# A change to a kernel

A Trainium2 kernel in Tile. Each change is traced through the code before it is run; then its result is given, and at the end why.

## The inputs

From the reference program:

~~~python
D_MODEL = 1024
BATCH = 1
SEQ = 256
DEPTH = 1
RET_HEADS = 4
RET_DK = 256
RET_DV = 512
RET_CHUNK = 128
RET_QK_W = RET_HEADS * RET_DK
RET_V_W = RET_HEADS * RET_DV
ATT_GROUPS = ((128, 1), (512, 4), (2048, 16))
N_ATT_GROUPS = len(ATT_GROUPS)
ATT_HEADS_PER_GROUP = 4
ATT_HEAD_DIM = 128
ATT_GROUP_W = ATT_HEADS_PER_GROUP * ATT_HEAD_DIM
N_ATT_HEADS = N_ATT_GROUPS * ATT_HEADS_PER_GROUP
REL_BUCKETS = 32
REL_MAX_DIST = 2048
D_FF = 4 * D_MODEL
N_BRANCHES = 2
RMS_EPS = 1e-6
GN_EPS = 1e-5
ROPE_BASE = 10000.0
IN_SIZES = ([RET_QK_W, RET_QK_W, RET_V_W, RET_V_W]
            + [ATT_GROUP_W] * (3 * N_ATT_GROUPS)
            + [D_MODEL] * N_BRANCHES)
IN_COLS = sum(IN_SIZES)
IN_OFFSETS = [sum(IN_SIZES[:i + 1]) for i in range(len(IN_SIZES) - 1)]
DEPTH_2 = 2
MLA_HEADS = 8
MLA_NOPE = 64
MLA_ROPE = 32
MLA_V = 64
MLA_Q_RANK = 256
MLA_KV_RANK = 128
Q_BLOCK = 128
POS_MAX_OFFSET = 4096
MLSTM_HEADS = 4
MLSTM_DH = 64
MLSTM_CHUNK = 64
M_INIT = -1e30
TOP_K = 2
def setup_inputs(seed=0):
    out = dict(first_inputs(seed))
    for name, value in second_inputs(seed + 1).items():
        if name != "x":
            out[name + "_2"] = value
    return out
def setup_inputs(seed=0):
    import zlib
    import numpy as np
    out = dict(_drawn_inputs(seed))
    spreads = {}
    factors = {'norm1_g': 3.435,
     'ret_gn_g': 5.767,
     'ret_gn_b': 5.675,
     'norm2_g': 2.747,
     'mla_q_norm_2': 8.0,
     'mla_kv_norm_2': 8.0,
     'mlstm_norm_2': 8.0,
     'ssd_conv_b_2': 8.0,
     'ssd_d_2': 8.0,
     'ssd_norm_2': 6.902,
     'router_group_b_2': 8.0,
     'router_expert_b_2': 7.161}
    for name, (base, spread) in spreads.items():
        noise = np.random.default_rng([zlib.crc32(name.encode()), seed]).standard_normal(out[name].shape)
        drawn = base * np.exp(spread * noise) if base else spread * noise
        out[name] = __import__('jax').numpy.asarray(drawn.astype(out[name].dtype))
    for name, factor in factors.items():
        out[name] = (out[name] * factor).astype(out[name].dtype)
    return out
~~~

## The kernel

This version passes the check below. Parts that the changes do not touch are left out, as marked.

~~~python
import itertools
import math
from contextlib import ExitStack, nullcontext
import numpy as np
import concourse.bass as bass
import concourse.tile as tile
from concourse import mybir
F32 = mybir.dt.float32
F32R = mybir.dt.float32r
I32 = mybir.dt.int32
AF = mybir.ActivationFunctionType
OP = mybir.AluOpType
AX = mybir.AxisListType
PSUM = bass.MemoryType.PSUM
DRAM = bass.MemoryType.DRAM
D = 1024
T = 256
KB = D // 128
# ... lines 19 to 23 left out
def host_constants():
# ... lines 25 to 48 left out
    sq = [
        (s == c), np.ones((128, 128)), (s <= c), (s >= c), (s < c), (s == 127 - c),
# ... lines 51 to 66 left out
class Kern:
    BANKS = {"mm": "X", "acc": "X", "A": "A", "y": "A", "B": "B", "gu": "B"}
    def __init__(self, tc, ctx, I, out):
        self.tc, self.nc, self.I, self.out = tc, tc.nc, I, out
        self.ctx = ctx
        self.cp = ctx.enter_context(tc.tile_pool(name="cp", bufs=1))
        self.ring = ctx.enter_context(tc.tile_pool(name="ring", bufs=3))
        self.xp = ctx.enter_context(tc.tile_pool(name="xp", bufs=2))
# ... lines 75 to 79 left out
    def psum(self, on=True):
        if self.pst is not None:
# ... lines 82 to 87 left out
    def ps(self, *shape, tag="sm"):
        tag = next(self.turns) if tag == "sm" else self.BANKS[tag]
        return self.pp.tile(list(shape), F32, name=self.nm("ps"), tag=tag, bufs=4 if tag == "X" else 2)
    def nm(self, s):
        self.n += 1
        return f"{s}_{self.n}"
    def small(self, *shape, tag="s", bufs=None, dt=F32):
        bufs = bufs or (16 if tag in ("s1", "s2", "s4") else 8)
        return self.sm.tile(list(shape), dt, name=self.nm(tag), tag=tag, bufs=bufs)
# ... lines 97 to 103 left out
    def wsplit(self, raw, pool=None, wtag="w", bufs=None):
# ... lines 105 to 111 left out
        with ExitStack() as c:
            for i in self.gate or ():
                c.enter_context(self.tc.issue_after(i.ins))
            self.nc.scalar.activation(hv, raw, AF.Copy)
            self.nc.vector.tensor_sub(lv, raw, hv)
        return hv, lv
    def wchunks(self, w, k0, k1, cols, free=None, **own):
        n = sum(c[1] for c in cols)
        step = CH // n
        for kb in range(k0, k1, step):
            m = min(step, k1 - kb)
# ... lines 123 to 126 left out
            self.gate = self.mark if free is not None and (kb - k0) // step >= free else None
# ... lines 128 to 136 left out
    def proj_nat(self, xT, w, cols, k0=0, k1=KB, tag="mm", apart=False, free=None):
        n = sum(c[1] for c in cols)
        acc = [self.ps(128, 512, tag=tag) for _ in range(2)]
        def run(kb, h, l, t):
            ts = slice(t * 128, t * 128 + 128)
            self.mm3(acc[t][:, :n], (xT[0][:, kb, ts], xT[1][:, kb, ts]), (h, l), kb == k0, kb == k1 - 1)
        chunks = self.wchunks(w, k0, k1, cols, free)
# ... lines 144 to 153 left out
    def proj_tr(self, xT, w, cols, k0=0, k1=KB, xk0=None, tag="mm", **own):
        n = sum(c[1] for c in cols)
        xk0 = k0 if xk0 is None else xk0
        nb = n // 128
        acc = [self.ps(128, 2, 256, tag=tag) for _ in range((nb + 1) // 2)]
        for kb, h, l in self.wchunks(w, k0, k1, cols, **own):
            kx = xk0 + kb - k0
            for b in range(nb):
                bs = slice(b * 128, b * 128 + 128)
                self.mm3(acc[b // 2][:, b % 2, :], (h[:, bs], l[:, bs]), (xT[0][:, kx, :], xT[1][:, kx, :]),
                         kb == k0 and b % 2 == 0, kb == k1 - 1 and (b % 2 == 1 or b == nb - 1))
        return acc
    def proj_wide(self, xT, w, kbs, acc, xk0=0, first=True, last=True, hold=0, after=None):
        held = []
# ... lines 168 to 170 left out
        for i, kb in enumerate(kbs):
            h, l = self.wsplit(self.wraw([(w[kb * 128 : kb * 128 + 128, 0:D].unsqueeze(1), 0)], 1, D))
# ... lines 173 to 184 left out
    def held_wide(self, xT, w, kbs, acc):
        held = [self.wsplit(self.wraw([(w[kb * 128 : kb * 128 + 128, 0:D].unsqueeze(1), 0)], 1, D)) for kb in kbs]
# ... lines 187 to 199 left out
    def split_to(self, hi, lo, src):
        return self.nc.scalar.activation(hi, src, AF.Copy), self.nc.vector.tensor_sub(lo, src, hi)
    def transposed(self, x, t, xT, tag="sm"):
        ts = slice(t * 128, t * 128 + 128)
        for b in range(0, KB, 4):
            p = self.ps(128, 4, 128, tag=tag)
            for j in range(4):
                self.nc.tensor.transpose(p[:, j], x[:, t, (b + j) * 128 : (b + j) * 128 + 128], self.ident)
# ... lines 208 to 210 left out
    def new_T(self, name):
        return [self.xp.tile([128, KB, 256], F32R, name=self.nm(name), tag="xt", bufs=2) for _ in range(2)]
    def new_x(self, name):
        return self.xp.tile([128, 2, D], F32, name=self.nm(name), tag="xn", bufs=2)
    def row(self, pool, ap, n, tag):
        t = pool.tile([128, n], F32, name=self.nm(tag), tag=tag, bufs=1)
        self.nc.scalar.dma_start(t, bass.AP(tensor=ap.tensor, offset=ap.offset, ap=[[0, 128], [1, n]]))
        return t
    def setup(self):
        nc, I = self.nc, self.I
# ... lines 221 to 223 left out
        self.ident, self.ones, self.tri, self.triB, self.stri, self.flip = (v(i) for i in range(6))
        self.mbF, self.mbB = v(6, 2), v(7, 2)
        self.p1 = self.cp.tile([128, 80], F32, name="p1")
# ... lines 227 to 232 left out
        nc.gpsimd.memset(self.mean[:, 0:1], -1.0 / D)
        nc.gpsimd.memset(self.mean[:, 1:2], -1.0 / (32 * D))
# ... lines 235 to 241 left out
    def load_cols(self, dst, src, n, tag="sm"):
        nc = self.nc
        r = self.ring.tile([128, CH], F32, name=self.nm("raw"), tag="raw", bufs=RAW_BUFS)[:, :128]
        nc.sync.dma_start(r[:n], src)
        p = self.ps(128, 512)
        nc.tensor.transpose(p[:, :n], r[:n], self.ident[:n, :n])
        nc.vector.tensor_copy(dst, p[:, :n])
    def first(self, done):
        nc, I, tc = self.nc, self.I, self.tc
        V, S, G, PE, SY = nc.vector, nc.scalar, nc.gpsimd, nc.tensor, nc.sync
# ... lines 252 to 259 left out
        p1 = self.p1
        sc = self.cp.tile([128, 8], F32, name="silu_c")
        th = self.small(128, 8, tag="s8")
        S.activation(th, c_t, AF.Tanh, scale=0.5)
        V.tensor_scalar(th, th, 1.0, 0.5, op0=OP.add, op1=OP.mult)
        V.tensor_mul(sc, th, c_t)
        rp = ExitStack()
        pa = rp.enter_context(tc.tile_pool(name="pa", bufs=1))
# ... lines 268 to 271 left out
        def ada_acc(cols, n, own, pe=None):
            wv = w_ada.rearrange("(p k) n -> p k n", k=8)
            acc = phase.tile([128, 512], F32, name=self.nm("ada"), tag="ada", bufs=2)[:, :n]
            step = CH // n
            for k0 in range(0, 8, step):
                parts, o = [], 0
                for src, width in cols:
                    parts.append((wv[:, k0 : k0 + step, src : src + width], o))
                    o += width
                raw = self.wraw(parts, step, n, pool=phase, tag="araw", bufs=ADA_BUFS if phase is pr else 2)
                if pe:
                    pe(raw, k0)
                for k in range(step):
                    if pe and k0 + k >= 8 - ADA_PE:
                        continue
                    if k0 + k == 0:
                        V.tensor_scalar(acc, raw[:, k, :], sc[:, 0:1], None, op0=OP.mult)
                    else:
                        V.scalar_tensor_tensor(acc, raw[:, k, :], sc[:, k0 + k : k0 + k + 1], acc, op0=OP.mult, op1=OP.add)
            return acc
        mod = self.cp.tile([128, 32], F32, name="mod")
        def ada_cols(which, kb, n, own):
            base = which * 3 * D
            p = self.ps(128, 512)
            def rest(raw, k0):
                for k in range(max(k0, 8 - ADA_PE), k0 + raw.shape[1]):
                    for j in range(2 * n):
                        PE.matmul(p[:, j : j + 1], raw[:, k - k0, j * 128 : j * 128 + 128], sc[:, k : k + 1], start=k == 8 - ADA_PE and j == 0, stop=False)
            acc = ada_acc([(base + kb * 128, n * 128), (base + D + kb * 128, n * 128)], 2 * n * 128, own, None if own else rest)
            for j in range(2 * n):
                PE.matmul(p[:, j : j + 1], acc[:, j * 128 : j * 128 + 128], self.ones[:, 0:1], start=(own or ADA_PE == 0) and j == 0, stop=j == 2 * n - 1)
            o = which * 16 + kb
            V.tensor_add(mod[:, o : o + n], p[:, 0:n], p1[:, o : o + n])
            for j in range(n):
                V.tensor_scalar(mod[:, o + 8 + j : o + 9 + j], p[:, n + j : n + j + 1], p1[:, o + 8 + j : o + 9 + j],
                                p1[:, 32 + which * 8 + kb + j : 33 + which * 8 + kb + j], op0=OP.add, op1=OP.mult)
        gd = self.dp.tile([2, D], F32, name="gate_rows")
        def ada_row(which, j):
            base = (2 + 3 * which) * D + j * 512
# ... lines 311 to 314 left out
            PE.matmul(p[:1], self.ones[:, 0:1], acc, start=True, stop=True)
# ... lines 316 to 320 left out
        def stats(x, t, junk, ssq, rstd):
# ... lines 322 to 325 left out
            self.rsqrt(rstd[:, t : t + 1], ssq[:, t : t + 1], 1.0 / D, 1e-6)
        hT = self.new_T("h1T")
# ... lines 328 to 330 left out
        for t in range(2):
            stats(x, t, xn, ssq, rstd)
            S.activation(xn[:, t], x[:, t], AF.Copy, scale=rstd[:, t : t + 1])
            for b in range(0, KB, 4):
                p = self.ps(128, 4, 128)
                for j in range(4):
                    PE.transpose(p[:, j], xn[:, t, (b + j) * 128 : (b + j) * 128 + 128], self.ident)
                if b:
                    V.tensor_copy(xT[:, b : b + 4, t * 128 : t * 128 + 128], p)
                else:
                    S.activation(xT[:, b : b + 4, t * 128 : t * 128 + 128], p, AF.Copy)
        self.load_cols(p1, I["p1"], 80)
        V.tensor_scalar(p1[:, 8:16], p1[:, 8:16], 1.0, None, op0=OP.add)
        V.tensor_scalar(p1[:, 24:32], p1[:, 24:32], 1.0, None, op0=OP.add)
        V.tensor_scalar(p1[:, 48:80], p1[:, 48:80], 0.5, None, op0=OP.mult)
        a_q = [self.ps(128, 2, 256, tag="mm") for _ in range(2)]
        a_k = [self.ps(128, 2, 256, tag="mm") for _ in range(2)]
        a_v = [self.ps(128, 512) for _ in range(2)]
        ada_cols(0, 0, 1, False)
        for kb in range(KB):
# ... lines 351 to 354 left out
            self.split_to(hT[0][:, kb, :], hT[1][:, kb, :], tmp)
# ... lines 356 to 358 left out
            xr = (hT[0][:, kb, :], hT[1][:, kb, :])
# ... lines 360 to 363 left out
            for t in range(2):
                ts = slice(t * 128, t * 128 + 128)
                self.mm3(a_v[t], (hT[0][:, kb, ts], hT[1][:, kb, ts]), (hv[:, 0], lv[:, 0]), kb == 0, kb == KB - 1)
# ... lines 367 to 381 left out
        def vcopy(acc, pool, tag):
            v = pool.tile([128, 2, 512], F32, name=self.nm(tag), tag=tag)
            S.activation(v[:, 0], acc[0], AF.Copy)
            S.activation(v[:, 1], acc[1], AF.Copy)
            return v
        def ret_out(rT, k0):
            for c in range(2):
                acc = self.proj_tr(rT, I["w_ret_out"], [(c * 512, 512)], k0, k0 + 8, xk0=0)
                for j in range(2):
                    dst = retT[:, c * 4 + 2 * j : c * 4 + 2 * j + 2]
                    if k0 == 0:
                        S.activation(dst, acc[j], AF.Copy)
# ... lines 394 to 396 left out
        for h in range(RET_H):
            if h == 2:
                a_q = self.proj_tr(hT, w_in, [(512, 512)])
                a_k = self.proj_tr(hT, w_in, [(1024 + 512, 512)])
# ... lines 401 to 405 left out
            if h:
                a_v = self.proj_nat(hT, w_in, [(2048 + h * 512, 512)])
# ... lines 408 to 417 left out
            a_g = self.proj_tr(hT, w_in, [(4096 + h * 512, 512)])
# ... lines 419 to 425 left out
            if h % 2 == 0:
                rT = [pr.tile([128, KB, 256], F32R, name=self.nm("rT"), tag="rT") for _ in range(2)]
            o = [self.ps(128, 512) for _ in range(2)]
# ... lines 429 to 442 left out
            for j in range(2):
                p = self.ps(128, 2, 256)
                for b in range(2):
                    blk = 2 * j + b
                    for t in range(2):
                        PE.transpose(p[:, b, t * 128 : t * 128 + 128], y[:, t, blk * 128 : blk * 128 + 128], self.ident)
                for b in range(2):
                    ch = h * 4 + 2 * j + b
                    S.activation(r[:, 2 * j + b], p[:, b], AF.Identity, bias=p1[:, 64 + ch : 65 + ch], scale=p1[:, 48 + ch : 49 + ch])
# ... lines 452 to 478 left out
        for g in range(ATT_G):
# ... lines 480 to 483 left out
            a = self.proj_tr(hT, w_in, [(base, 512)])
            qT = pt.tile([128, 4, 256], F32, name=self.nm("qT"), tag="qT")
            for j in range(2):
                S.activation(qT[:, 2 * j : 2 * j + 2].rearrange("p b (t i) -> p (b t) i", i=128), backwards(a[j].rearrange("p b (t i) -> p (b t) i", i=128)),
                             AF.Copy, scale=ATT_D ** -0.5)
            a = self.proj_tr(hT, w_in, [(base + 512, 512)])
            kT = pt.tile([128, 4, 256], F32, name=self.nm("kT"), tag="kT")
            for j in range(2):
                S.activation(kT[:, 2 * j : 2 * j + 2], a[j], AF.Copy)
            v = vcopy(self.proj_nat(hT, w_in, [(base + 1024, 512)]), pt, "av")
# ... lines 494 to 497 left out
            for h in range(4):
# ... lines 499 to 508 left out
                for j in range(3):
                    PE.transpose(p[:, j * 128 : j * 128 + 128], s[:, j * 128 : j * 128 + 128], self.ident)
                e = pt.tile([128, 384], F32, name=self.nm("e"), tag="e", bufs=1)
                S.activation(e, p[:, :384], AF.Copy)
# ... lines 513 to 521 left out
            for _ in range(2 if g else 1):
# ... lines 523 to 527 left out
        for gate in range(2):
            for c in range(2):
                a = self.proj_tr(hT, w_in, [(6144 + 4608 + gate * D + c * 512, 512)])
# ... lines 531 to 541 left out
        W = [self.small(128, 4, 2, tag="s8") for _ in range(3)]
# ... lines 543 to 554 left out
        for g in range(3):
            V.tensor_mul(W[g], W[g], tot)
            for t in range(2):
                for h in range(4):
                    hs = slice(h * 128, h * 128 + 128)
                    if g == 0:
                        S.activation(att[:, t, hs], o_all[0][:, t, hs], AF.Copy, scale=W[g][:, h, t : t + 1])
# ... lines 562 to 571 left out
        for c in range(2):
            a = self.proj_tr(attT, I["w_att_out"], [(c * 512, 512)], 0, 4)
            for j in range(2):
# ... lines 575 to 577 left out
                S.activation(retT[:, bs], retT[:, bs], AF.Copy, scale=0.5)
# ... lines 579 to 582 left out
        pm = pm_.enter_context(tc.tile_pool(name="pm", bufs=2))
        g1 = self.row(pm, gd[0:1], D, "g1")
        g2 = self.row(pm, gd[1:2], D, "g2")
        gf = self.row(pm, I["norm_f_g"], D, "gf")
        x1 = self.new_x("x1")
        h2T = self.new_T("h2T")
        junk = pm.tile([128, 2, D], F32, name="junk", bufs=1)
        acc = [[self.ps(128, 512, tag="mm") for _ in range(2)] for _ in range(2)]
        def residual(dst, src, acc, gate, t, ms):
            for c in range(2):
# ... lines 593 to 596 left out
                S.activation(junk[:, t, cs], dst[:, t, cs], AF.Square, scale=D ** -0.5, accum_out=ms[:, c : c + 1])
        def rms(rstd, ms):
            t = self.small(128, 1, tag="s1")
            G.tensor_scalar(t, ms[:, 0:1], ms[:, 1:2], 1e-6, op0=OP.add, op1=OP.add)
            G.tensor_tensor(rstd, t, self.mhalf[:, 0:1], op=OP.pow)
        def second_norm(t):
            ms, rstd = self.small(128, 2, tag="s2"), self.small(128, 1, tag="s1")
            residual(x1, x, acc, g1, t, ms)
            rms(rstd, ms)
            ts = slice(t * 128, t * 128 + 128)
            for b in range(0, KB, 4):
                cs = slice(b * 128, b * 128 + 512)
                S.activation(junk[:, t, cs], x1[:, t, cs], AF.Copy, scale=rstd)
                p = self.ps(128, 4, 128)
                tmp = pm.tile([128, 4, 128], F32, name=self.nm("ht"), tag="ht")
                for j in range(4):
                    kb = b + j
                    PE.transpose(p[:, j], junk[:, t, kb * 128 : kb * 128 + 128], self.ident)
# ... lines 615 to 623 left out
        acc = [[self.ps(128, 512) for _ in range(2)] for _ in range(2)]
        nf = D_FF // 512
        def ff1(f):
            a = self.proj_tr(h2T, I["w_ff1"], [(f * 512, 512)], **(dict(pool=pm, wtag="f", bufs=4) if f == 0 else {}))
            hh = [pm.tile([128, 4, 256], F32R, name=self.nm("ffh"), tag=f"ffh{i}") for i in range(2)]
            for j in range(2):
# ... lines 630 to 632 left out
                self.split_to(hh[0][:, 2 * j : 2 * j + 2], hh[1][:, 2 * j : 2 * j + 2], r)
            return hh
        x2 = self.new_x("x2")
        def final(t):
            ms, rstd = self.small(128, 2, tag="s2"), self.small(128, 1, tag="s1")
# ... lines 638 to 643 left out
        def ff2(f, hh):
            self.proj_wide(hh, I["w_ff2"], list(range(f * 4, f * 4 + 4)), acc, xk0=f * 4, first=f == 0, last=f == nf - 1,
# ... lines 646 to 654 left out
    def second_setup(self):
        nc, I = self.nc, self.I
        V, S, G, SY = nc.vector, nc.scalar, nc.gpsimd, nc.sync
# ... lines 658 to 676 left out
        V.tensor_scalar(kk, kk, big, None, op0=OP.subtract)
# ... lines 678 to 696 left out
        for l in range(2):
# ... lines 698 to 701 left out
            for kb in range(KB):
                self.nc.tensor.matmul(p, self.ones, self.gw[:, l, kb], start=kb == 0, stop=kb == KB - 1)
# ... lines 704 to 706 left out
        V.tensor_add(self.sel, self.ident[:48, 0:16], self.ident[:48, 32:48])
        self.count = pc.tile([128, 1], F32, name="count")
        V.memset(self.count, 0.0)
    def residual2(self, r, t, c, x, acc, sums, nm, _):
        V = self.nc.vector
# ... lines 712 to 716 left out
    def squares(self, r, t, c, acc, _, nm, ssq):
        self.nc.scalar.activation(acc, r[:, t, c * 512 : c * 512 + 512], AF.Square, scale=1.0 / 32, bias=nm[:, 1:2], accum_out=ssq[:, c : c + 1])
    def deviation(self, ssq):
        G = self.nc.gpsimd
        rs, u = self.small(128, 1, tag="s1"), self.small(128, 1, tag="s1")
# ... lines 722 to 724 left out
    def sums(self):
        return tuple(self.small(128, 2, tag="s2") for _ in range(3))
    def normalize(self, r, t, x, acc, rows):
        V = self.nc.vector
# ... lines 729 to 734 left out
        nm, rs = sums[1], self.deviation(sums[2])
# ... lines 736 to 740 left out
    def layer(self, l, x, xT, rounds, track, done):
        nc, I, tc = self.nc, self.I, self.tc
        V, S, G, PE, SY = nc.vector, nc.scalar, nc.gpsimd, nc.tensor, nc.sync
# ... lines 744 to 746 left out
        pa = st_.enter_context(tc.tile_pool(name=f"mix{self.nm('')}", bufs=2))
# ... lines 748 to 760 left out
        for t in range(2):
            V.tensor_scalar(cn[:, t, 0:256], a[t][:, 0:256], rst[:, t, 0:1], None, op0=OP.mult)
            V.tensor_scalar(cn[:, t, 256:384], a[t][:, 256:384], rst[:, t, 1:2], None, op0=OP.mult)
            S.activation(qn[:, t, 8, 64:96], a[t][:, 384:416], AF.Copy)
# ... lines 765 to 778 left out
        for b in range(3):
            p = self.ps(128, 2, 256, tag="A")
            for t in range(2):
                PE.transpose(p[:, 0, t * 128 : t * 128 + 128], cn[:, t, b * 128 : b * 128 + 128], self.ident)
            tmp = pa.tile([128, 256], F32, name=self.nm("g"), tag="th")
            S.activation(tmp, p[:, 0], AF.Copy, scale=p2[:, b : b + 1])
# ... lines 785 to 789 left out
        S.activation(e, e, AF.Exp, scale=-1.0)
        V.tensor_scalar(z, e, 2.0, None, op0=OP.add)
# ... lines 792 to 797 left out
        V.scalar_tensor_tensor(e, e, 1.0, z, op0=OP.add, op1=OP.mult)
        V.tensor_scalar(e, e, 2.0, None, op0=OP.mult)
        sp = pa.tile([128, 2, 16], F32, name=self.nm("sp"), tag="sp", bufs=1)
        V.scalar_tensor_tensor(sp, v16, 0.0, e, op0=OP.max, op1=OP.add)
# ... lines 802 to 808 left out
        p = self.ps(128, 2, 16, tag="B")
# ... lines 810 to 812 left out
        PE.matmul(p[:, 0, b_], self.ones, R[:, 1, b_], start=False, stop=False)
        PE.matmul(p[:, 1, f], self.ones, R[:, 0, f], start=False, stop=False)
# ... lines 815 to 826 left out
        p = self.ps(128, 2, 256, tag="B")
        for t in range(2):
            PE.transpose(p[:48, 0, t * 128 : t * 128 + 128], UC[:, t], self.ident)
# ... lines 830 to 835 left out
        S.activation(us, ur, AF.Copy)
        V.tensor_sub(us[32:48], ur[32:48], us[32:48])
        p = self.ps(128, 4, 16, tag="B")
        for d in range(2):
            for t in range(2):
                PE.transpose(p[:, d * 2 + t, :], ur[:16, 1 + d, t * 128 : t * 128 + 128], self.ident[:16, :16])
# ... lines 842 to 847 left out
        def conv(j, acc):
# ... lines 849 to 851 left out
            S.activation(xp_[:, :, 2:258], acc, AF.Copy)
# ... lines 853 to 857 left out
            th = pa.tile([128, 2, 256], F32, name=self.nm("th"), tag="th")
            S.activation(th, zc[:, 2 * j : 2 * j + 2], AF.Tanh)
            V.scalar_tensor_tensor(zc[:, 2 * j : 2 * j + 2], th, 1.0, zc[:, 2 * j : 2 * j + 2], op0=OP.add, op1=OP.mult)
# ... lines 861 to 864 left out
        for t in range(2):
            ts = slice(t * 128, t * 128 + 128)
            for c in range(2):
# ... lines 868 to 871 left out
                S.activation(qn[:, t, c * 4 : c * 4 + 4], p[:, :384].rearrange("p (h c) -> p h c", c=96), AF.Copy)
# ... lines 873 to 875 left out
            tt = [self.small(128, 9, 16, tag="rp", bufs=4) for _ in range(4)]
# ... lines 877 to 888 left out
        for t in range(2):
            PE.transpose(p[:96, 0, t * 128 : t * 128 + 128], qn[:, t, 8], self.ident)
        V.tensor_copy(kr[64:96], p[64:96, 0])
        v = pa.tile([128, 2, 512], F32, name=self.nm("v"), tag="v", bufs=1)
        for t in range(2):
# ... lines 894 to 896 left out
            S.activation(v[:, t], p, AF.Copy)
        qTs, kTs = [], []
        for hp in range(4):
# ... lines 900 to 904 left out
            S.activation(kT[:64], p[:64], AF.Copy)
# ... lines 906 to 908 left out
        def attend(hp):
            p = self.ps(128, 2, 256, tag="A")
            for j in range(2):
                for t in range(2):
                    PE.transpose(p[:96, j, t * 128 : t * 128 + 128], qn[:, t, hp * 2 + j], self.ident)
            qT = pa.tile([96, 2, 256], F32, name=self.nm("qT"), tag="qT")
            S.activation(qT, p[:96], AF.Copy)
            kT = kTs[hp]
            PTs = []
            for j in range(2):
# ... lines 919 to 923 left out
                V.tensor_reduce(mx, p, axis=AX.X, op=OP.max)
                V.tensor_scalar(mx, mx, -(96.0 ** -0.5), None, op0=OP.mult)
                P = pa.tile([128, 2, 256], F32, name=self.nm("P"), tag="cv")
                for t in range(2):
                    S.activation(P[:, t], p[:, t], AF.Exp, bias=mx[:, t : t + 1], scale=96.0 ** -0.5, accum_out=den[:, t, h : h + 1])
                p = self.ps(128, 2, 256, tag="A")
                for s in range(2):
                    for t in range(2):
                        PE.transpose(p[:, s, t * 128 : t * 128 + 128], P[:, t, s * 128 : s * 128 + 128], self.ident)
                PT = pa.tile([128, 2, 256], F32, name=self.nm("PT"), tag="PT")
                S.activation(PT, p, AF.Copy)
                PTs.append(PT)
# ... lines 936 to 948 left out
            q = self.ps(128, 256, tag="B")
# ... lines 950 to 969 left out
        def space(h):
            g = h // 2
            if h == 0:
                p = self.ps(128, 2, 256, tag="B")
                for t in range(2):
                    for b in range(2):
                        PE.transpose(p[:, t, b * 128 : b * 128 + 128], zc[:, b, t * 128 : t * 128 + 128], self.ident)
                S.activation(xs, p, AF.Copy)
                for k in range(2):
                    p = self.ps(128, 2, 256, tag="B")
# ... lines 980 to 982 left out
                    S.activation(cbs[k], p, AF.Copy)
# ... lines 984 to 992 left out
            p = self.ps(128, 2, 64, tag="B")
# ... lines 994 to 997 left out
        def space_end(g):
# ... lines 999 to 1005 left out
            for t in range(2):
                S.activation(H[:, t, 768 + g * 128 : 896 + g * 128], yy[:, t, gc], AF.Copy, scale=rst[:, t : t + 1])
        a_qk = [self.ps(128, 2, 256, tag="mm") for _ in range(2)]
        a_vo = [self.ps(128, 512, tag="mm") for _ in range(2)]
# ... lines 1010 to 1015 left out
        def bulk(i):
            for _ in range(2):
# ... lines 1018 to 1028 left out
            if i == 3:
                S.activation(mq[:, 0:2], a_qk[0], AF.Copy)
                S.activation(mq[:, 2:4], a_qk[1], AF.Copy, scale=0.125)
            if i == 7:
                for t in range(2):
                    S.activation(v65[:, t, :, 0:64], a_vo[t][:, 0:256].rearrange("p (h c) -> p h c", c=64), AF.Copy)
                    S.activation(to[:, t], a_vo[t][:, 256:512], AF.Tanh, scale=0.5)
        ND = pa.tile([128, 2, 2, 4, 65], F32, name=self.nm("ND"), tag="ND", bufs=1)
        def memory(h):
# ... lines 1038 to 1042 left out
            S.activation(qk, p, AF.Copy)
# ... lines 1044 to 1053 left out
            S.activation(ND[:, :, :, h], p, AF.Copy)
        hT = self.new_T("hT")
        r = self.new_x("r1")
        def heads_T(b):
            p = self.ps(128, 2, 256, tag="B")
            for t in range(2):
                PE.transpose(p[:, 0, t * 128 : t * 128 + 128], H[:, t, b * 128 : b * 128 + 128], self.ident)
            src = p[:, 0]
            if b >= 4:
                src = pa.tile([128, 256], F32, name=self.nm("tg"), tag="th")
                S.activation(src, p[:, 0], AF.Copy, scale=p2[:, 35 + b : 36 + b])
            self.split_to(hT[0][:, b], hT[1][:, b], src)
        def memory_end(hp):
# ... lines 1067 to 1073 left out
            hh = pa.tile([128, 2, 2, 2, 64], F32, name=self.nm("hh"), tag="th")
            for t in range(2):
                V.tensor_mul(hh[:, t], NDv[:, t, :, :, 0:64], dn[:, t].unsqueeze(3).to_broadcast([128, 2, 2, 64]))
            hs = pa.tile([128, 2, 2, 64], F32, name=self.nm("hsum"), tag="hs")
            V.tensor_add(hs, hh[:, :, 0], hh[:, :, 1])
# ... lines 1079 to 1082 left out
            V.tensor_reduce(mu, hs, axis=AX.X, op=OP.add)
            V.tensor_scalar(mu, mu, 1.0 / 64, None, op0=OP.mult)
            V.tensor_sub(hs, hs, wide(mu))
            S.activation(hh[:, :, 0], hs, AF.Square)
            V.tensor_reduce(va, hh[:, :, 0], axis=AX.X, op=OP.add)
# ... lines 1088 to 1093 left out
        acc, wides = [], [int(u[1]) for u in ORDER if u[0] == "W"]
        def wide(b):
            if not acc:
                a = [self.ps(128, 512, tag="mm") for _ in range(4)]
                acc.extend([a[c], a[2 + c]] for c in range(2))
            self.proj_wide(hT, w_out, [b], acc, first=b == wides[0], last=False)
# ... lines 1100 to 1103 left out
        xh = self.new_T("xh")
        xh = [a.rearrange("p a b -> p (a b)").rearrange("p (t d) -> p t d", t=2) for a in xh]
        og = self.small(128, 2, 4, tag="og", bufs=1)
        gm = self.small(128, 2, tag="gm", bufs=1)
        place = self.small(128, 2, 2, tag="pl", bufs=1)
        P = self.P = self.lp.tile([128, 2, 512], F32R, name=self.nm("P"), tag="P", bufs=1)
        half = [slice(c * 512, c * 512 + 512) for c in range(2)]
        nms, rs, rTs, nr, last = [], [], [], [], []
        def rows(t, c):
# ... lines 1113 to 1117 left out
            for j in range(4):
                PE.transpose(p[:, j], r[:, t, (4 * c + j) * 128 : (4 * c + j) * 128 + 128], self.ident)
            return lambda: S.activation(rTs[t][:, 4 * c : 4 * c + 4], p, AF.Copy)
        def logits(t):
            p = self.ps(128, 20, tag="B")
# ... lines 1123 to 1127 left out
        def deviation(t):
            rs.append(self.deviation(nms[t][2]))
            nr.append(self.small(128, 1, tag="s1"))
            G.tensor_tensor(nr[t], rs[t], nms[t][1][:, 0:1], op=OP.mult)
        def groups(t, p, out):
            V.scalar_tensor_tensor(lg[:, t], self.gs[:, l, 0:20], nms[t][1][:, 0:1], p, op0=OP.mult, op1=OP.add)
            V.scalar_tensor_tensor(lg[:, t], lg[:, t], rs[t], self.gs[:, l, 20:40], op0=OP.mult, op1=OP.add)
            yield from self.first_max(lg[:, t, 0:4], gm[:, t : t + 1], og[:, t])
            p = self.ps(128, 4, tag="B")
            PE.matmul(p, self.stri, og[:, t], start=True, stop=t == 0)
            if t:
                PE.matmul(p, self.ones, og[:, 0], start=False, stop=True)
            out.append(p)
            V.tensor_tensor_reduce(self.small(128, 4, tag="s8"), self.gbase, og[:, t], 1.0, 0.0, OP.mult, OP.add, place[:, t, 1:2])
        def slots(t, p):
            V.tensor_tensor_reduce(self.small(128, 4, tag="s8"), p, og[:, t], 1.0, 0.0, OP.mult, OP.add, place[:, t, 0:1])
            yield
            yield from self.select(P, place, 0, t)
        def shares(t):
            one, four = lambda: self.small(128, 1, tag="s1"), lambda: self.small(128, 4, tag="s8")
            d, e = (self.small(128, 8, tag="s8") for _ in range(2))
            el4, el, rest, ce, o1, o2 = self.small(128, 4, 4, tag="s32"), four(), four(), four(), four(), four()
            m1, m2, gs, q = one(), one(), one(), one()
            V.tensor_mul(el4, lg[:, t, 4:20].rearrange("p (g e) -> p g e", g=4), og[:, t].unsqueeze(2).to_broadcast([128, 4, 4]))
# ... lines 1152 to 1154 left out
            V.tensor_reduce(el, el4.rearrange("p g e -> p e g"), axis=AX.X, op=OP.add)
            yield
            V.tensor_reduce(m1, el, axis=AX.X, op=OP.max)
# ... lines 1158 to 1164 left out
            V.tensor_reduce(gs, e[:, 0:4], axis=AX.X, op=OP.add)
            yield
            yield from self.first_max(rest, m2, o2)
            V.tensor_tensor_reduce(four(), o2, e[:, 4:8], 1.0, 0.0, OP.mult, OP.add, m2)
            yield
            V.scalar_tensor_tensor(q, m2, 1.0, gs, op0=OP.add, op1=OP.mult)
            yield
            V.scalar_tensor_tensor(ce, o2, m2, o1, op0=OP.mult, op1=OP.add)
            yield
            V.reciprocal(q, q)
            yield
            V.scalar_tensor_tensor(comb[:, t].rearrange("p (g e) -> p g e", g=4), og[:, t].unsqueeze(2).to_broadcast([128, 4, 4]), q,
                                   ce.unsqueeze(1).to_broadcast([128, 4, 4]), op0=OP.mult, op1=OP.mult)
        def normal(t, c):
            S.activation(r[:, t, half[c]], r[:, t, half[c]], AF.Identity, scale=rs[t], bias=nr[t])
            last.append(S.activation(xh[0][:, t, half[c]], r[:, t, half[c]], AF.Copy))
            return lambda: V.tensor_sub(xh[1][:, t, half[c]], r[:, t, half[c]], xh[0][:, t, half[c]])
        def step(g, n=1):
            for _ in range(n):
                next(g, None)
        def mixed(a, b, n=1):
            for _ in a:
                step(b, n)
        comb = self.small(128, 2, 16, tag="comb", bufs=1)
        run = self.held_wide(hT, w_out, LAST, acc)
        self.early = [self.wsplit(self.wraw(*self.gate_up_chunk(l, 0, 2 * j))) for j in range(EARLY)]
        with tc.manual_schedule():
            run(0, 0)
            run(0, 1)
            copy = rows(0, 0)
            run(1, 0)
            copy()
            copy = rows(0, 1)
            run(1, 1)
            copy()
            squares(0, 0)
            squares(0, 1)
            deviation(0)
            copy = rows(1, 0)
            p0 = logits(0)
            copy()
            copy = rows(1, 1)
            squares(1, 0)
            copy()
            p1 = logits(1)
            squares(1, 1)
            deviation(1)
            at = []
            for _ in groups(0, p0, at):
                pass
# ... lines 1215 to 1239 stand in the diff
    def first_max(self, src, mx, oh, find=True):
        V = self.nc.vector
        r1 = self.small(128, 1, tag="s1")
        if find:
            V.tensor_reduce(mx, src, axis=AX.X, op=OP.max)
            yield
        V.scalar_tensor_tensor(oh, src, mx, self.rank, op0=OP.is_equal, op1=OP.mult)
        yield
        V.tensor_reduce(r1, oh, axis=AX.X, op=OP.max)
        yield
        V.tensor_scalar(oh, oh, r1, None, op0=OP.is_equal)
        yield
    def select(self, P, place, rd, t):
        V = self.nc.vector
        slot = self.small(128, 1, tag="s1")
        V.tensor_scalar(slot, place[:, t, 0:1], 127.5, 1024.0, op0=OP.is_lt if rd else OP.is_gt, op1=OP.mult)
        yield
        V.scalar_tensor_tensor(slot, slot, place[:, t, 1:2], place[:, t, 0:1], op0=OP.add, op1=OP.add)
        yield
        if rd:
            V.tensor_scalar(slot, slot, -128.0 * rd, None, op0=OP.add)
        V.tensor_scalar(P[:, t], self.iota, slot, None, op0=OP.is_equal)
        yield
    def moe(self, l, x, og, comb, place, xh, xp, ends, rounds, track, done):
        nc, I, tc = self.nc, self.I, self.tc
        V, S, G, PE, SY = nc.vector, nc.scalar, nc.gpsimd, nc.tensor, nc.sync
        p2 = self.p2[:, l * 59 : l * 59 + 59]
        P = self.P
        st_ = ExitStack()
        pa = st_.enter_context(tc.tile_pool(name=f"moe{self.nm('')}", bufs=2))
        xg = [pa.tile([128, KB, 512], F32R, name=self.nm("xg"), tag=f"xg{i}", bufs=1) for i in range(2)]
        def gained(p, hf):
            for j in range(KB // 2):
                tmp = pa.tile([128, 2, 256], F32, name=self.nm("tmp"), tag=f"yh{j % 2}")
# ... lines 1274 to 1280 stand in the diff
                kbs, ss = slice(2 * j, 2 * j + 2), slice(hf * 256, hf * 256 + 256)
                i = self.split_to(xg[0][:, kbs, ss], xg[1][:, kbs, ss], tmp)
            return i
        def gather(hf):
# ... lines 1285 to 1300 stand in the diff
                for t in range(2):
                    for _ in self.select(P, place, rd, t):
                        pass
                gather(0)
            Pf = P.bitcast(F32)
            cs_ = pa.tile([128, 4, 4], F32, name=self.nm("cslot"), tag="cslot", bufs=1)
            PT = pa.tile([128, 4, 256], F32R, name=self.nm("PT"), tag="PT", bufs=1)
            acc, ys = [], {}
            count = itertools.count()
            def load(parts, nkb, n):
                i = next(count)
                if self.early:
                    return self.early.pop(0)
                far = HI_BUFS + RAW_BUFS <= i < HI_BUFS + RAW_BUFS + FAR_BUFS
                self.gate = ends if i < EARLY + FREE else self.mark if i < EARLY + HI_BUFS else None
                w = self.wsplit(self.wraw(parts, nkb, n, **(dict(pool=pa, tag="far", bufs=FAR_BUFS) if far else {})))
# ... lines 1317 to 1323 stand in the diff
                                  start=g == 0 and t == 0, stop=g == 3 and t == 1)
                V.tensor_copy(cs_, p[:, :, :])
            def gate_up(i, hh):
                hT = None
                g, e = divmod(i, 4)
                gs_ = slice(g * 128, g * 128 + 128)
                pg = self.ps(128, 512, tag="gu")
                for k0 in range(0, KB, 2):
                    hi, lo = load(*self.gate_up_chunk(l, i, k0))
# ... lines 1333 to 1347 stand in the diff
                    PE.transpose(p[:, j], hh[:, j * 128 : j * 128 + 128], self.ident)
                hT = [pa.tile([128, 2, 128], F32R, name=self.nm("ehT"), tag=f"ehT{i}") for i in range(2)]
                self.split_to(hT[0], hT[1], p)
                return hT
            def down(i, hT):
                g, e = divmod(i, 4)
                if e == 0:
                    ys[g] = [self.ps(128, 512, tag="y") for _ in range(2)]
                w = [load([(I["w_down"][l, i, j * 128 : j * 128 + 128].unsqueeze(1), 0)], 1, D) for j in range(2)]
                for c in range(2):
                    cs = slice(c * 512, c * 512 + 512)
                    for j in range(2):
                        self.mm3(ys[g][c], (hT[0][:, j], hT[1][:, j]), (w[j][0][:, 0, cs], w[j][1][:, 0, cs]), e == 0 and j == 0, e == 3 and j == 1)
                if e == 3:
                    yh = []
                    for c in range(2):
                        yh.append([pa.tile([128, 512], F32R, name=self.nm("yh"), tag=f"yh{k}") for k in range(2)])
                        self.split_to(yh[c][0], yh[c][1], ys[g][c])
                    ys[g] = yh
            def scatter(g, t):
# ... lines 1368 to 1398 stand in the diff
                    for c in range(2):
                        cs = slice(c * 512, c * 512 + 512)
                        V.scalar_tensor_tensor(x[:, t, cs], acc[c][t], 1.0 / ALPHA, x[:, t, cs], op0=OP.mult, op1=OP.add)
                else:
                    self.normalize(out, t, x, [acc[c][t] for c in range(2)], ln2)
                    done(t, out)
        st_.close()
        return out
ALPHA = 4 ** 0.25
CH = 1024
RAW_BUFS = 6
HI_BUFS = 6
ADA_BUFS = 3
ADA_PE = 2
FAR_BUFS = 5
# ... lines 1414 to 1420 stand in the diff
    a = {k: np.asarray(v) for k, v in inp.items()}
    A = np.ascontiguousarray
    blk = lambda v: v.reshape(-1, 128)
    r = {}
    r["x"] = A(a["x"][0])
    r["c"] = A(a["c"][0])
    for n in ("w_ada", "w_in", "w_ret_out", "w_att_out", "w_o", "w_ff1", "w_ff2", "b_ada"):
        r[n] = A(a[n][0])
    r["rel_bias"] = A(a["rel_bias"])
    r["norm_f_g"] = A(a["norm_f_g"])
    b = a["b_ada"][0].reshape(6, 8, 128)
    r["p1"] = A(np.concatenate([b[0], b[1], b[3], b[4], blk(a["norm1_g"][0]), blk(a["norm2_g"][0]),
                                blk(a["ret_gn_g"][0]), blk(a["ret_gn_b"][0])]))
    rows = []
    for l in range(2):
        rows += [blk(a["mla_q_norm_2"][l]), blk(a["mla_kv_norm_2"][l]), blk(a["ssd_conv_w_2"][l]),
                 blk(a["ssd_conv_b_2"][l]), blk(a["mlstm_norm_2"][l]), blk(a["ssd_norm_2"][l]),
                 blk(a["ln1_g_2"][l]), blk(a["ln1_b_2"][l])]
    r["p2"] = A(np.concatenate(rows))
    r["positions"] = A(a["positions_2"][0])
    for n in ("w_in", "mla_w_uq", "mla_w_ukv", "w_out", "ln1_g", "ln1_b", "ln2_g", "ln2_b"):
        r[n if n in ("mla_w_uq", "mla_w_ukv", "w_out") or n[:2] == "ln" else n + "_2"] = A(a[n + "_2"])
    for n in ("w_gate", "w_up", "w_down"):
        r[n] = A(a[f"expert_{n}_2"])
    r["rows"] = A(np.concatenate([a["mlstm_gate_bias_2"].reshape(2, 16), a["ssd_dt_bias_2"].reshape(2, 8), a["ssd_a_log_2"].reshape(2, 8),
                                  a["ssd_d_2"], a["router_group_b_2"], a["router_expert_b_2"].reshape(2, 16)], 1))
    r["w_router"] = A(np.concatenate([a["router_group_w_2"], a["router_expert_w_2"].transpose(0, 2, 1, 3).reshape(2, D, 16)], 2))
    r.update(host_constants())
    return r
def build(tc, I, out, part=0):
    nc = tc.nc
    with ExitStack() as ctx:
        k = Kern(tc, ctx, I, out)
        tile_ = lambda ap, t: ap[t * 128 : t * 128 + 128]
        put = lambda dst: lambda t, x: nc.sync.dma_start(tile_(dst, t), x[:, t])
        if part == 1:
            k.first(put(out))
            k.psum(False)
            return
        keep = k.dp.tile([T, D], F32, name="keep")
        nxt = {}
        def turn(tag):
            def f(t, x):
                if t == 0:
                    nxt["xT"] = k.new_T("xT")
                k.transposed(x, t, nxt["xT"], tag=tag)
            return f
# ... lines 1468 to 1486 left out
        k.lp = ctx.enter_context(tc.tile_pool(name="lp", bufs=1))
        k.iota = k.lp.tile([128, 512], F32, name="iota")
        nc.sync.dma_start(k.iota, I["k_iota"])
        layers = lambda x, rounds, track: k.layer(1, k.layer(0, x, nxt["xT"], rounds, track, turn("y")), nxt["xT"], rounds, track, put(out))
        layers(x, 1, True)
        ci = k.cp.tile([128, 1], I32, name="count_i")
        nc.vector.tensor_copy(ci, k.count)
# ... lines 1494 to 1502 left out
def kernel(**inputs):
# ... lines 1504 to 1510 left out
    out = nc.dram_tensor("out_0_dram", (T, D), F32, kind="ExternalOutput").ap()
# ... lines 1512 to 1514 left out
    return r.results[0]["out_0_dram"].reshape(1, T, D)
~~~

## The check

Each version is built for the chip and then run in the instruction-level simulator with its race detector on. The run must end, and the outputs must be finite and agree with the reference within bounds. A version can fail by a data race, a semaphore race, a deadlock, NaN or inf, wrong values, a read of memory that it has not written, or a refusal by the build. The simulator fills memory that was never written with NaN and refuses most reads of bytes that still belong to an earlier tile. Tile gives a tile its slot at its first write; tiles of one tag take their slots in the order in which the code first writes them, while other ready work may be reordered; a deadlock over slots is found when the kernel is built.

## Change 1, to the kernel above

~~~diff
--- before.py
+++ after.py
@@ -1215,25 +1215,30 @@
             low = [normal(0, 0), normal(0, 1), normal(1, 0), normal(1, 1)]
             sh = [shares(0), shares(1)]
             step(sh[0], 5)
-            mixed(groups(1, p1, at), slots(0, at[0]))
+            g1 = groups(1, p1, at)
+            mixed(slots(0, at[0]), g1)
             xp = [self.ps(128, 2, 256, tag="acc") for _ in range(4)]
+            take = lambda t, c, i: self.gather(xp, xh, P, 0, t, c, i)
+            take(0, 0, 0)
+            step(g1, 20)
             low[0]()
-            self.gather(xp, xh, P, 0, 0, 0)
+            take(0, 0, 1)
+            take(0, 1, 0)
             mixed(slots(1, at[1]), sh[0])
             low[1]()
-            self.gather(xp, xh, P, 0, 0, 1)
+            take(0, 1, 1)
             for c in range(2):
+                take(1, c, 0)
                 ends = [last[-1], low[2 + c]()]
-                self.gather(xp, xh, P, 0, 1, c)
+                take(1, c, 1)
             step(sh[0], 30)
             step(sh[1], 30)
         st_.close()
         return self.moe(l, r, og, comb, place, xh, xp, ends, rounds, track, done)
-    def gather(self, p, xh, P, hf, t, c):
+    def gather(self, p, xh, P, hf, t, c, i):
         for kb in range(4 * c, 4 * c + 4):
-            for i in range(2):
-                self.nc.tensor.matmul(p[kb // 2][:, kb % 2], xh[i][:, t, kb * 128 : kb * 128 + 128], P[:, t, hf * 256 : hf * 256 + 256],
-                                      start=t == 0 and i == 0 and kb % 2 == 0, stop=t == 1 and i == 1 and kb % 2 == 1)
+            self.nc.tensor.matmul(p[kb // 2][:, kb % 2], xh[i][:, t, kb * 128 : kb * 128 + 128], P[:, t, hf * 256 : hf * 256 + 256],
+                                  start=t == 0 and i == 0 and kb % 2 == 0, stop=t == 1 and i == 1 and kb % 2 == 1)
     def gate_up_chunk(self, l, i, k0):
         ks = slice(k0 * 128, k0 * 128 + 256)
         return [(self.I[n][l, i, ks].rearrange("(k p) n -> p k n", p=128), o) for n, o in (("w_gate", 0), ("w_up", 256))], 2, 512
@@ -1274,7 +1279,7 @@
                 for i in range(2):
                     kb = 2 * j + i
                     g, b = p2[:, 43 + kb : 44 + kb], p2[:, 51 + kb : 52 + kb]
-                    if i:
+                    if j % 2:
                         V.tensor_scalar(tmp[:, i], p[j][:, i], g, b, op0=OP.mult, op1=OP.add)
                     else:
                         S.activation(tmp[:, i], p[j][:, i], AF.Identity, scale=g, bias=b)
@@ -1285,16 +1290,10 @@
             p = [self.ps(128, 2, 256, tag="acc") for _ in range(4)]
             for t in range(2):
                 for c in range(2):
-                    self.gather(p, xh, P, hf, t, c)
+                    for i in range(2):
+                        self.gather(p, xh, P, hf, t, c, i)
             return gained(p, hf)
         self.mark = gained(xp, 0)
-        if track:
-            cnt = self.small(128, 1, tag="s1")
-            p = self.ps(128, 4, tag="gu")
-            for t in range(2):
-                PE.matmul(p, self.ones, og[:, t], start=t == 0, stop=t == 1)
-            V.tensor_reduce(cnt, p, axis=AX.X, op=OP.max)
-            V.tensor_max(self.count, self.count, cnt)
         out = self.new_x("mout")
         for rd in range(rounds):
             if rd:
@@ -1317,7 +1316,7 @@
                 self.gate = None
                 return w
             def shares():
-                p = self.ps(128, 4, 4, tag="gu")
+                p = self.ps(128, 4, 4, tag="y")
                 for g in range(4):
                     for t in range(2):
                         PE.matmul(p[:, g], Pf[:, t, g * 128 : g * 128 + 128], comb[:, t, g * 4 : g * 4 + 4],
@@ -1333,15 +1332,20 @@
                     for j in range(2):
                         kb = k0 + j
                         self.mm3(pg, (xg[0][:, kb, gs_], xg[1][:, kb, gs_]), (hi[:, j], lo[:, j]), kb == 0, kb == KB - 1)
-                    if k0 == 0 and hh is not None:
-                        hT = turned(hh)
-                    if k0 == 6 and i == 0:
+                    if k0 == 0 and i == 1:
                         shares()
-                th = pa.tile([128, 256], F32, name=self.nm("th"), tag="th")
-                hh = pa.tile([128, 256], F32, name=self.nm("hh"), tag="hh")
-                S.activation(th, pg[:, 0:256], AF.Silu)
-                V.scalar_tensor_tensor(hh, pg[:, 256:512], cs_[:, g, e : e + 1], th, op0=OP.mult, op1=OP.mult)
-                return hh, hT
+                    if k0 == (2 if i == 1 else 0) and i:
+                        hT = turned(hh())
+                def gated():
+                    th = pa.tile([128, 256], F32, name=self.nm("th"), tag="th")
+                    hh = pa.tile([128, 256], F32, name=self.nm("hh"), tag="hh")
+                    S.activation(th, pg[:, 0:256], AF.Silu)
+                    V.scalar_tensor_tensor(hh, pg[:, 256:512], cs_[:, g, e : e + 1], th, op0=OP.mult, op1=OP.mult)
+                    return hh
+                if i == 0:
+                    return gated, None
+                hh = gated()
+                return lambda: hh, hT
             def turned(hh):
                 p = self.ps(128, 2, 128, tag="gu")
                 for j in range(2):
@@ -1368,31 +1372,42 @@
                 for c in range(2):
                     for k in range(2):
                         PE.matmul(acc[c][t], PT[:, g, t * 128 : t * 128 + 128], ys[g][c][k], start=g == 0 and k == 0, stop=g == 3 and k == 1)
+            def turned_places():
+                for g in range(0, 4, 2):
+                    p = self.ps(128, 2, 256, tag="acc")
+                    for j in range(2):
+                        for t in range(2):
+                            PE.transpose(p[:, j, t * 128 : t * 128 + 128], Pf[:, t, (g + j) * 128 : (g + j) * 128 + 128], self.ident)
+                    S.activation(PT[:, g : g + 2], p, AF.Copy)
+            def top():
+                cnt = self.small(128, 1, tag="s1")
+                p = self.ps(128, 4, tag="acc")
+                for t in range(2):
+                    PE.matmul(p, self.ones, og[:, t], start=t == 0, stop=t == 1)
+                V.tensor_reduce(cnt, p, axis=AX.X, op=OP.max)
+                V.tensor_max(self.count, self.count, cnt)
             hh = None
             for i in range(16):
                 hh, hT = gate_up(i, hh)
-                if i == SECOND:
-                    gather(1)
-                    acc += [[self.ps(128, 512, tag="acc") for _ in range(2)] for _ in range(2)]
-                if i == 1 and rd == 0:
-                    g1, b1 = self.row(pa, I["ln1_g"][l], D, "lng"), self.row(pa, I["ln1_b"][l], D, "lnb")
-                    for t in range(2):
-                        V.tensor_mul(x[:, t], x[:, t], g1)
-                        V.tensor_add(x[:, t], x[:, t], b1)
-                    ln2 = self.row(pa, I["ln2_g"][l], D, "lng"), self.row(pa, I["ln2_b"][l], D, "lnb")
-                if i == 0:
-                    for g in range(0, 4, 2):
-                        p = self.ps(128, 2, 256, tag="y")
-                        for j in range(2):
-                            for t in range(2):
-                                PE.transpose(p[:, j, t * 128 : t * 128 + 128], Pf[:, t, (g + j) * 128 : (g + j) * 128 + 128], self.ident)
-                        S.activation(PT[:, g : g + 2], p, AF.Copy)
-                else:
+                if i > 0:
                     if i % 4 == 1 and i > 4:
                         for t in range(2):
                             scatter(i // 4 - 1, t)
                     down(i - 1, hT)
-            down(15, turned(hh))
+                if i == SECOND:
+                    gather(1)
+                    turned_places()
+                    if track:
+                        top()
+                    acc += [[self.ps(128, 512, tag="acc") for _ in range(2)] for _ in range(2)]
+                if rd == 0 and NAT <= i < NAT + 4:
+                    t, j = divmod(i - NAT, 2)
+                    if t + j == 0:
+                        ln1 = self.row(pa, I["ln1_g"][l], D, "lng"), self.row(pa, I["ln1_b"][l], D, "lnb")
+                    (V.tensor_add if j else V.tensor_mul)(x[:, t], x[:, t], ln1[j])
+                if i == 12:
+                    ln2 = self.row(pa, I["ln2_g"][l], D, "lng"), self.row(pa, I["ln2_b"][l], D, "lnb")
+            down(15, turned(hh()))
             for t in range(2):
                 scatter(3, t)
                 if rd < rounds - 1:
@@ -1414,7 +1429,8 @@
 G1_FREE = 1
 EARLY = 4
 FREE = 2
-SECOND = 1
+SECOND = 2
+NAT = 3
 ORDER = "A0 B0 S0 B1 A1 B2 S1 B3 A2 B4 S2 B5 A3 B6 S3 F0 B7 T0 F1 M0 M1 W0 T1 T2 M2 T3 E0 M3 W1 T6 T4 E1 T7 W2 W3 W6 W7 T5".split()
 LAST = [4, 5]
 def layout(inp):
~~~

### Trace

**Step 1. Hunks in order.**
- Manual schedule: `groups(1)` becomes generator `g1`, stepped behind `slots(0)`. The gather is cut by hi/lo index `i`. It touches `xp` (tag `acc`, X banks), `P`, `xh`, `at` (B banks) and `place`.
- `self.gather` gains `i` and loses its inner loop.
- `gained`: the engine is picked by `j % 2` instead of `i`. It touches `tmp` tags `yh0`/`yh1` and X banks.
- Inner `gather(hf)` gets an `i` loop. The early count block is removed.
- `shares`: its PSUM tile moves from tag `gu` (B) to `y` (A).
- `gate_up`: expert 0's activation is deferred in `gated`. `shares()` runs in expert 1 after k0=0, and `turned` after k0=2.
- Loop: `turned_places` and `top` use X at i=2, ln1 is spread over i=3..6, and ln2 rows load at i=12. `down(15, turned(hh()))`.
- `SECOND` 1→2, `NAT` = 3.

**Step 2. Generators by hand.** Is everything that `take(0, 0, 0)` reads already written? `mixed(slots(0, at[0]), g1)` runs all of `slots(0)`. Its yields are one after the reduce and three in `select` with rd=0, so four. The line `V.tensor_scalar(P[:, t], self.iota, slot, ...)` comes before the fourth yield, so P[:,0] is written. `g1` takes four steps: two `lg` operations and the max, then the rank product, the second reduce and the final `is_equal` on `og[:,1]`. Its matmul and `out.append(p)` have not run. `step(g1, 20)` runs them, and `next(g, None)` absorbs exhaustion. `slots(1, at[1])` is built later, when `at` has two entries. `place[:,1,1:2]` is written at the end of `g1`, before `select` for t=1 reads it.

**Step 3. The hi and lo halves.** Could a lo half be read too early?
- `take(0,0,0)` and `take(0,1,0)` read `xh[0][:,0]`, written by `normal(0,0)` and `normal(0,1)`.
- `low[0]()` precedes `take(0,0,1)`, and `low[1]()` precedes `take(0,1,1)`.
- `low[2 + c]()` sits in `ends`, before `take(1,c,1)`.
- P[:,1] comes from `slots(1)`, which `mixed` drains before any `take(1,...)`.

Each half is written before its reader. `ends` still holds the last ACT copy and the vector subtract, as the gates expect.

**Step 4. Written bits in an X bank.** Each `xp[b]` is [128,2,256] fp32, which is 2048 bytes and one bank. For xp[0] the order is now kb0 i0 with start true, kb1 i0 with start false, then kb0 i1, kb1 i1, and the t=1 pairs. The PSUM page of the Trainium skill says that `first_mm` clears the whole bank's bits, and that a later matmul overwrites where the bit is clear and adds where it is set. So kb1 i0 overwrites its own 256 columns and the rest accumulate. There is one start per bank, always first. For xp[2] the first write is `take(0,1,0)` at kb=4, which is even and has start true. Stop falls on kb odd, t=1, i=1, the last matmul of its bank. In `gather(hf)` the nest t, c, i gives the same order within each bank. No second start clears a partial sum.

**Step 5. X slots at the first takes.** There are four X slots, held by the `wide` accumulators. Their last shown users are the runs and `squares(0,0)` to `squares(1,1)`, all written before `normal`. xp[0] and xp[1] are first written by `take(0,0,0)`, later than those. No release lies behind a waiting instruction.

**Step 6. B slots in the manual part.** The order is p0, p1, at[0], at[1] with two slots. at[1] needs a slot; p1's last read is the first `lg` operation of `g1`, at its first step. at[0] was already read by `slots(0)`. Both releases precede.

**Step 7. Small tiles.** Does s8 (8 slots) overflow? One share set declares seven, plus one scratch tile of `tensor_tensor_reduce`, released by that same instruction. `sh[1]` starts only after `step(sh[0], 30)`. At most eight are live. For s1, `nr` and `rs[0]` end at the normals and `rs[1]` at the second `lg` operation of `g1`; the new order adds only one early `r1` and one `slot`, well under 16.

**Step 8. `gained`.** For j=0 both `i` halves go to ACT with scale and bias; for j=1 both go to the vector engine with mult and add. The function is the same and the pointer scalars are [128,1] slices of `p2`. `tmp` is full before `split_to`. One engine now reads each bank first. The four xp tiles are released.

**Step 9. Deferred gate.** Could `gated` see the wrong variables or an unwritten `cs_`? Call i=0 returns its own closure over `pg`, `g=0`, `e=0`. In call i=1, k0=0 runs matmuls and then `shares()`, which writes all 16 columns of `cs_` with `V.tensor_copy`. At k0=2, `k0 == (2 if i == 1 else 0) and i` is true, and `turned(hh())` evaluates `hh()` first, which reads `cs_[:, 0, 0:1]` after that copy. Expert 1's own `gated()` runs at the end; it rebinds `hh`, and `lambda: hh` returns the tile. i=2 calls `turned(hh())` at k0=0. The last call is `down(15, turned(hh()))`. For i=0 the `and i` term is 0, so `None` is never called.

**Step 10. B slots in the loop.** pg0 and pg1 fill both. The third tile is `turned`'s p. Does it wait on something later? pg0's last reader is the `scalar_tensor_tensor` inside `hh()`, traced before p's first transpose. p ends with `split_to`; pg1 ends at its `gated`; pg2 and then the next p follow. At the middle trip i=8 there are one pg and one p. Never three are live.

**Step 11. A slots.** The `shares` tile is first, released by its copy into `cs_`. Then `down(0)` writes ys[0][0] and ys[0][1]. These live until `down(3)` at i=4, and ys[1] begins in `down(4)` at i=5. Later rounds start after ys[3] has been split. Two suffice.

**Step 12. X slots in the loop.** At i=2, `gather(1)` takes four, and `gained` reads them. `turned_places` takes two, each read by `S.activation(PT[:, g : g + 2], ...)`. `top` takes one, read by `tensor_reduce`. Then the four `acc` tiles are first written at `scatter(0, t)` at i=5. PT for g=0..3 is complete at i=2, before that. The hf=1 columns of `xg` are first needed at g=2, i=8.

**Step 13. Lifetimes.** `og`, `xh` and `P` are now read at i=2. Their next tiles come with the next layer, `done`, or a round's `select`, all after i=15. `tmp` tags `yh0`/`yh1` are released at i=2, and the `yh` tiles come at i=4. `cnt` and `self.count` receive the same maximum, only later.

**Step 14. ln rows.** i=3: t=0 mul by ln1[0]. i=4: t=0 add ln1[1]. i=5 and i=6 do t=1. `x` is next used in the final scatter. ln2 loads at i=12 into single-buffered `lng`/`lnb`, whose readers ended at i=6, and `normalize` reads it after i=15. A further round loads ln2 again, unread in between, and ln1 is applied only at rd=0.

**Step 15. Weight ring.** Load order is unchanged: four early, four for expert 1, two for `down(0)`. Expert 1's third load needs an early pair, released by pg0's matmuls, which do not wait on the deferred gate. The gates point at `ends` and `mark`, both traced earlier. No new backward wait appears.

**Step 16. Weighing.** No fault was found. The riskiest new access is expert 0's deferred read of `cs_` while pg0 holds a B slot; it closes on `shares()` standing at k0=0 of i=1 and on `hh()` being evaluated before `turned` writes its tile. The left-out lines of `rows` and `logits` are not touched by the reorder. The forecast is that the version passes.

Verdict before the run: it passes the check (chance of passing: 90 in 100).

### Result

The version passed the check.

## Why change 1 passed

A near version deadlocked:

~~~text
DeadlockException: Deadlock detected!
Tile ps_1487_8556 (needed by I-8557, InstMatmult from kernel.py::1322) is waiting for a slot of tag 'B' of pool 'pp_1' (bufs=2); all of that tag's slots are held by ps_1482_8517, ps_1483_8542.
Tile whi_1531_8712 (needed by I-8714, InstActivation from kernel.py::115) is waiting for a slot of tag 'whi' of pool 'ring' (bufs=6); all of that tag's slots are held by whi_1507_8624, whi_1510_8630, whi_1514_8650, whi_1520_8670, whi_1523_8683, whi_1526_8696.
[cut]
~~~

From that version to this one:

~~~diff
--- before.py
+++ after.py
@@ -1317,5 +1317,5 @@
                 return w
             def shares():
-                p = self.ps(128, 4, 4, tag="gu")
+                p = self.ps(128, 4, 4, tag="y")
                 for g in range(4):
                     for t in range(2):
~~~

The change lets pg0 outlive expert 0. `gated` for i == 0 is called only at `hT = turned(hh())`, in expert 1 after k0 == 2, and pg0's reader inside it also needs `cs_`, written by `shares()` after k0 == 0. By then expert 1's matmuls have first-written pg1, so pg0 and pg1 hold both slots of tag B ("gu", bufs 2).

`p = self.ps(128, 4, 4, tag="y")` keeps this right. The tile takes an A slot, which ys[0] does not ask for until `down(0)`. `cs_` is copied, pg0 is read, and its B slot is free for the transpose tile.

The near version differs only in `tag="gu"`. Its message has ps_1487 waiting for a B slot held by ps_1482 and ps_1483, likely pg0 and pg1. The circle is: shares tile, pg0's release, `cs_`, shares tile. The whi wait likely follows from the stalled matmuls.

Before the change "gu" was safe because `shares()` ran in expert 0, with pg0 the only pg tile yet written, and the turned tile came later. The rule, slot at first write and B's two buffers, comes from the stated Tile behaviour and the code; the message confirms it.

On a chip. No chip run of this version is shown, and a pass in the simulator leaves that open.

The trace in hindsight. The forecast was right. Steps 10 and 11 decide it: pg0 and pg1 "fill both", and the `shares` tile comes first in A.

Step 16 is false where the `cs_` read "closes on `shares()` standing at k0=0 of i=1 and on `hh()` being evaluated before `turned` writes its tile". The near version has both and deadlocks; the closing line is `tag="y"`. No step asked what "gu" would have done.

The counts hold on recount: four yields of `slots(0)`, eight s8 tiles, `scatter(0, t)` at i=5, hf=1 columns at i=8. Step 5 leaned on left-out lines for the last users of the X banks; the pass settles that, and the weight ring of step 15, for the build and simulator only.

To carry over. When a consumer is deferred past the next tile of its PSUM tag, list the tiles of that tag then live and check that whatever the consumer waits for takes its slot from a tag with one free.
